# A change to a kernel

A Trainium2 kernel in raw Bass. Each change is traced through the code before it is run; then its result is given, and at the end why.

## The inputs

From the reference program:

~~~python
D_MODEL = 1024
BATCH = 1
SEQ = 1024
DEPTH = 1
N_META = 16
NORM_EPS = 1e-6
RWKV_HEADS = 16
RWKV_HEAD_DIM = 64
RWKV_WIDTH = RWKV_HEADS * RWKV_HEAD_DIM
DECAY_LORA = 64
AAA_LORA = 64
GATE_LORA = 128
RWKV_GN_EPS = 64e-5
RWKV_COLS = 3 * RWKV_WIDTH + DECAY_LORA + AAA_LORA + GATE_LORA
DIFF_HEADS = 8
DIFF_HEAD_DIM = 64
DIFF_V_DIM = 2 * DIFF_HEAD_DIM
DIFF_QK_WIDTH = DIFF_HEADS * 2 * DIFF_HEAD_DIM
DIFF_V_WIDTH = DIFF_HEADS * DIFF_V_DIM
DIFF_COLS = 2 * DIFF_QK_WIDTH + DIFF_V_WIDTH
ROPE_THETA = 500000.0
ROPE_DIM = DIFF_HEAD_DIM // 4
Q_BLOCK = 128
GATE_COLS = 2 * D_MODEL
IN_COLS = RWKV_COLS + DIFF_COLS + GATE_COLS
N_GROUPS = 4
EXPERTS_PER_GROUP = 8
N_EXPERTS = N_GROUPS * EXPERTS_PER_GROUP
TOP_K = 2
EXPERT_FF = 512
MOE_BLOCK = 128
kernel_name = 'hybrid_rwkv7_diffattn_hmoe'
~~~

The reference program's inputs, by name, type and shape:

~~~text
x: float32 [1, 1024, 1024]
meta_tokens: float32 [16, 1024]
norm1_w: float32 [1, 1024]
w_in: float32 [1, 1024, 8448]
rwkv_mu: float32 [1, 3328]
rwkv_w0: float32 [1, 1024]
rwkv_w2: float32 [1, 64, 1024]
rwkv_a0: float32 [1, 1024]
rwkv_a2: float32 [1, 64, 1024]
rwkv_g2: float32 [1, 128, 1024]
rwkv_k_k: float32 [1, 1024]
rwkv_k_a: float32 [1, 1024]
rwkv_r_k: float32 [1, 16, 64]
rwkv_ln_w: float32 [1, 1024]
rwkv_ln_b: float32 [1, 1024]
q_norm_w: float32 [1, 64]
k_norm_w: float32 [1, 64]
lambda_q1: float32 [1, 64]
lambda_k1: float32 [1, 64]
lambda_q2: float32 [1, 64]
lambda_k2: float32 [1, 64]
diff_subln_w: float32 [1, 128]
w_branch_rwkv: float32 [1, 1024, 1024]
w_branch_diff: float32 [1, 1024, 1024]
w_out: float32 [1, 1024, 1024]
norm2_w: float32 [1, 1024]
router_group_w: float32 [1, 1024, 4]
router_group_b: float32 [1, 4]
router_expert_w: float32 [1, 1024, 32]
router_expert_b: float32 [1, 32]
expert_w_gate: float32 [1, 32, 1024, 512]
expert_w_up: float32 [1, 32, 1024, 512]
expert_w_down: float32 [1, 32, 512, 1024]
~~~

## The kernel

This version passes the check below. Parts that the changes do not touch are left out, as marked.

~~~python
import math
from contextlib import ExitStack
import numpy as np
import concourse.bass as bass
from concourse import mybir
F32 = mybir.dt.float32
F32R = mybir.dt.float32r
I32 = mybir.dt.int32
U32 = mybir.dt.uint32
ALU = mybir.AluOpType
ACT = mybir.ActivationFunctionType
AX = mybir.AxisListType
META, SEQ, D = 16, 1024, 1024
T = META + SEQ
TT = 104
NT = T // TT
# ... lines 17 to 26 left out
ROPE, THETA = DD // 4, 500000.0
OPEN = 16
# ... lines 29 to 33 left out
    def __init__(self, eng, sem, start=0):
        self.eng, self.sem, self.n = eng, sem, start
# ... lines 36 to 40 left out
    def sb(name, shape, dt=F32):
        return st.enter_context(nc.sbuf_tensor(name, shape, dt))
# ... lines 43 to 45 left out
    def sem(name, first=OPEN):
        sems.append((nc.alloc_semaphore(name), first))
        return sems[-1][0]
# ... lines 49 to 56 left out
def constants(nc, c):
    with ExitStack() as st:
        sb, ps, sem, begin = scope(nc, st)
        zeroed = sem("ident_zeroed")
        block = begin()
        @block.gpsimd
        def _(pool):
            nc.gpsimd.memset(c.eps[:], EPS).then_inc(zeroed, 1)
            nc.gpsimd.memset(c.ident[:], 0.0).then_inc(zeroed, 1)
            pool.wait_ge(zeroed, 2 + OPEN)
            nc.gpsimd.affine_select(out=c.ident[:], in_=c.ident[:], compare_op=ALU.not_equal, fill=1.0,
                                    base=0, pattern=[[-1, 128]], channel_multiplier=1).then_inc(zeroed, 1)
            pool.wait_ge(zeroed, 3 + OPEN)
def norm1(nc, c):
    with ExitStack() as st:
        sb, ps, sem, begin = scope(nc, st)
# ... lines 73 to 94 left out
        def _(sp):
# ... lines 96 to 99 left out
            with sp.Fori(1, NT // 2) as i:
                for s in range(2):
                    sp.wait_ge(h_used, 2 * i + s - 1 + OPEN)
                    sp.dma_start(h[:, s, :], c.x[0, bass.ds((2 * i + s) * TT - META, TT), :]).then_inc(h_in[s], 16)
        @block.scalar
        def _(act):
            with act.Fori(0, NT // 2) as i:
                for s in range(2):
                    act.wait_ge(h_in[s], 16 * i + (32 if s == 0 else 16) + OPEN)
                    nc.scalar.activation(sq[:], h[:, s, :], ACT.Square,
                                         accum_out=ms[:, s:s + 1]).then_inc(sq_done, 1)
                    act.wait_ge(sq_done, 2 * i + s + 1 + OPEN)
                    nc.scalar.activation(rs[:, s:s + 1], ms[:, s:s + 1], ACT.Sqrt, bias=c.eps[0:TT, :],
                                         scale=1.0 / D).then_inc(rs_done, 1)
                    act.wait_ge(scaled, 4 * i + 2 * s + 2 + OPEN)
                    nc.scalar.copy(c.uH[:, :, bass.ds((2 * i + s) * TT, TT)], v[:, s]).then_inc(high, 1)
        @block.vector
        def _(dve):
            dve.wait_ge(w_in, 16 + OPEN)
            with dve.Fori(0, NT // 2) as i:
                for s in range(2):
# ... lines 121 to 133 left out
                    here = bass.ds((2 * i + s) * TT, TT)
# ... lines 135 to 137 left out
        def _(pe):
            with pe.Fori(0, NT // 2) as i:
                for s in range(2):
                    pe.wait_ge(u_done, 2 * i + s + 1 + OPEN)
                    pe.wait_ge(scaled, 4 * i + OPEN)
                    for k in range(KD):
                        last = nc.tensor.transpose(pt[:, s, k // 4, (k % 4) * TT:(k % 4 + 1) * TT],
                                                   u[:, s, k::KD], c.ident[0:TT, 0:TT])
                    last.then_inc(t_done, 1)
def project_features(nc, c):
    with ExitStack() as st:
        sb, ps, sem, begin = scope(nc, st)
# ... lines 150 to 161 left out
        zeroed = sem("pf_zeroed")
# ... lines 163 to 167 left out
        def _(pool):
            nc.gpsimd.memset(zero[:], 0.0).then_inc(zeroed, 1)
        @block.sync
        def _(sp):
            for s in range(2):
                sp.dma_start(w[:, s], w_v[:, :, s * 128:s * 128 + 128]).then_inc(w_ready[s], 16)
            sp.wait_ge(zeroed, 1 + OPEN)
            with sp.Fori(NE, NBLK) as n:
                sp.dma_start(c.yD[bass.ds(n * SLOTS, SLOTS), :], zero[:]).then_inc(cleared, 16)
            for lo, hi, shift in ((1, RI, 0), (RI, RI + GI, GATE_COL - RWKV_COLS)):
                with sp.Fori(lo, hi) as i:
                    for s in range(2):
                        sp.wait_ge(low[s], i + OPEN)
                        sp.dma_start(w[:, s], w_v[:, :, bass.ds((2 * i + s) * 128 + shift, 128)]).then_inc(w_ready[s], 16)
# ... lines 182 to 201 left out
        def split_high(act, s, i):
            act.wait_ge(w_ready[s], 16 * i + 16 + OPEN)
            act.wait_ge(product[s], i + OPEN)
            nc.scalar.copy(wH[:, s], w[:, s]).then_inc(high[s], 1)
# ... lines 206 to 209 left out
        def _(act):
            split_high(act, 0, 0)
            split_high(act, 1, 0)
            with act.Fori(0, RI + GI) as i:
                read_out(act, 0, i)
                nc.scalar.copy(ev[:, 0, :].rearrange("p (n t) -> p n t", n=NCOL),
                               acc[:, 0, :, 0:CW]).then_inc(copied[0], 1)
                for s in range(2):
                    act.wait_ge(copied[s], i + 1 + OPEN)
                    split_high(act, s, i + 1)
                    act.dma_start(c.pT[bass.ds(2 * i + s, 1)].rearrange("o p t -> (o p) t"),
# ... lines 221 to 233 left out
def project_heads(nc, c):
    NB = 2 * D // 512
    G = 512 // DD
    with ExitStack() as st:
        sb, ps, sem, begin = scope(nc, st)
# ... lines 239 to 254 left out
        tp = ps("ph_tp", [128, 2, 512])
# ... lines 256 to 268 left out
        turned = sem("ph_turned")
# ... lines 270 to 275 left out
        U = 2 * NT
# ... lines 277 to 279 left out
        def _(sp):
# ... lines 281 to 284 left out
            with sp.Fori(0, NB + 2) as i:
                sp.wait_ge(low, i + OPEN)
                sp.dma_start(w[:], w_v[:, :, bass.ds(i * 512 + DIFF_COL, 512)]).then_inc(w_ready, 16)
# ... lines 288 to 293 left out
        def split_high(act, b, blk):
            act.wait_ge(w_ready, 16 * blk + 16 + OPEN)
            nc.scalar.copy(wH[:, b], w[:]).then_inc(high, 1)
# ... lines 297 to 300 left out
        def _(pe):
            def turn(i, u):
                pe.wait_ge(roped, U * i + u + 1 + OPEN)
                pe.wait_ge(staged, (U * i + u) // 1 - 1 + OPEN) if u >= 2 else pe.wait_ge(staged, U * i + OPEN)
                for k in range(4):
                    last = nc.tensor.transpose(tp[:, u % 2, k * TT:(k + 1) * TT],
                                               qn[:, u % 2, k * 128:(k + 1) * 128], c.ident[0:TT, 0:TT])
                last.then_inc(turned, 1)
            with pe.Fori(0, NI) as i:
                for u in range(U):
                    b, t = divmod(u, NT)
# ... lines 312 to 315 left out
                    if u >= 1:
                        turn(i, u - 1)
                turn(i, U - 1)
            pe.wait_ge(normed, QK + OPEN)
            for u in range(U):
                b, t = divmod(u, NT)
# ... lines 322 to 327 left out
        def _(act):
            def stage(i, u):
                b, t = divmod(u, NT)
                act.wait_ge(turned, U * i + u + 1 + OPEN)
                if t == 0:
                    act.wait_ge(stored[b], 16 * i + OPEN)
                nc.scalar.copy(stg[:, b, :, t * TT:(t + 1) * TT],
                               tp[:, u % 2, 0:4 * TT].rearrange("p (k t) -> p k t", k=4)).then_inc(staged, 1)
                if t == NT - 1:
                    act.wait_ge(staged, U * i + u + 1 + OPEN)
                    act.dma_start(c.qkT[bass.ds(8 * i + 4 * b, 4)].rearrange("k p t -> p k t"),
# ... lines 339 to 341 left out
            with act.Fori(0, NI) as i:
                for u in range(U):
# ... lines 344 to 349 left out
                    nc.scalar.activation(rs[:, s, :], ms[:, s, :], ACT.Sqrt, bias=c.eps[0:TT, :],
# ... lines 351 to 356 left out
            for u in range(U):
                b, t = divmod(u, NT)
# ... lines 359 to 361 left out
                nc.scalar.copy(vst[:, u % 2, :], acc[:, u % 2, :]).then_inc(v_copied, 1)
# ... lines 363 to 367 left out
        def _(dve):
# ... lines 369 to 373 left out
            for part in range(2):
                with dve.Fori(part * (NI // 2), (part + 1) * (NI // 2)) as i:
                    ch = Chain(dve, vec, 2 * U * i)
                    for u in range(U):
# ... lines 378 to 383 left out
                        if u >= 2:
                            dve.wait_ge(turned, U * i + u - 1 + OPEN)
                        else:
                            dve.wait_ge(turned, U * i + OPEN)
# ... lines 388 to 395 left out
        def _(pool):
            pool.wait_ge(tables, 64 + OPEN)
            with pool.Fori(0, NI) as i:
                ch = Chain(pool, rope_step, 3 * U * i)
                for u in range(U):
                    b, t = divmod(u, NT)
                    pool.wait_ge(normed, U * i + u + 1 + OPEN)
                    q3 = qn[:, u % 2, :].rearrange("p (g d) -> p g d", g=G)
                    h = ROPE // 2
                    cs = cos[:, t, :].unsqueeze(1).to_broadcast([TT, G, ROPE])
                    sn = sin[:, t, :].unsqueeze(1).to_broadcast([TT, G, ROPE])
                    ch(nc.gpsimd.tensor_tensor(ra[:], q3[:, :, 0:ROPE], cs, ALU.mult))
                    ch(nc.gpsimd.tensor_tensor(rb[:, :, 0:h], q3[:, :, h:ROPE], sn[:, :, 0:h], ALU.mult))
                    ch(nc.gpsimd.tensor_tensor(rb[:, :, h:ROPE], q3[:, :, 0:h], sn[:, :, h:ROPE], ALU.mult))
                    nc.gpsimd.tensor_tensor(q3[:, :, 0:ROPE], ra[:], rb[:], ALU.add).then_inc(roped, 1)
                    pool.wait_ge(roped, U * i + u + 1 + OPEN)
# ... lines 412 to 418 stand in the diff
        lams = sb("at_lams", [TT, 4, DD])
        lj = sb("at_lj", [TT, 2, DD])
        ls = sb("at_ls", [TT, 2])
        le = sb("at_le", [TT, 2])
        nlam = sb("at_nlam", [TT, 1])
        nmx = sb("at_nmx", [TT, 2, 2])
# ... lines 425 to 431 stand in the diff
        osq = sb("at_osq", [TT, 128])
        S = [ps(f"at_S{n}", [TT, 1536]) for n in range(2)]
        tp = ps("at_tp", [TT, 512])
        pv = ps("at_pv", [TT, 512])
        tables = sem("at_tables")
        lam_sum = sem("at_lam_sum")
# ... lines 438 to 443 stand in the diff
        maxed = [sem(f"at_maxed{n}") for n in range(2)]
        exped = [sem(f"at_exped{n}") for n in range(2)]
        mixed = sem("at_mixed")
        turned = sem("at_turned")
        moved = sem("at_moved")
        pv_done = sem("at_pv_done")
        o_done = sem("at_o_done")
        squared = sem("at_squared")
# ... lines 452 to 454 left out
        U = 2 * NT
        GR = [-(-(t + 1) // 4) for t in range(NT)]
        BEFORE = [sum(GR[u2 % NT] for u2 in range(u)) for u in range(U + 1)]
        NG = BEFORE[U]
        @block.sync
        def _(sp):
            for j, src in enumerate((c.lambda_q1, c.lambda_k1, c.lambda_q2, c.lambda_k2)):
                sp.dma_start(lams[:, j, :], src.to_broadcast([TT, DD])).then_inc(tables, 16)
# ... lines 463 to 469 stand in the diff
        def _(pool):
            nc.gpsimd.memset(mask[:], 0.0).then_inc(mask_made, 1)
# ... lines 472 to 521 stand in the diff
            for j in range(2):
                nc.vector.tensor_tensor_reduce(out=lj[:, j, :], in0=lams[:, 2 * j, :], in1=lams[:, 2 * j + 1, :],
                                               scale=1.0, scalar=0.0, op0=ALU.mult, op1=ALU.add,
                                               accum_out=ls[:, j:j + 1]).then_inc(lam_sum, 1)
            dve.wait_ge(lam_exp, 1 + OPEN)
            LAMBDA0 = 0.8 - 0.6
            ch = Chain(dve, vec)
            ch(nc.vector.tensor_tensor(nlam[:], le[:, 1:2], le[:, 0:1], ALU.subtract))
            ch(nc.vector.tensor_scalar(nlam[:], nlam[:], -LAMBDA0, None, ALU.add))
            dve.wait_ge(mask_made, 2 + OPEN)
            def maxima(i, u, ch):
                t = u % NT
                for n in range(2):
                    dve.wait_ge(scored[n], U * i + u + 1 + OPEN)
                    ch(nc.vector.tensor_tensor(S[n][:, t * TT:(t + 1) * TT], S[n][:, t * TT:(t + 1) * TT],
                                               mask[:], ALU.add))
                    nc.vector.tensor_reduce(nmx[:, u % 2, n:n + 1], S[n][:, 0:(t + 1) * TT], AX.X, ALU.max,
                                            negate=True).then_inc(maxed[n], 1)
            def mix(i, u, ch):
# ... lines 541 to 550 stand in the diff
                dve.wait_ge(pv_done, U * i + u + 1 + OPEN)
                dve.wait_ge(stored[s], 16 * (U // 2 * i + u // 2) + OPEN)
# ... lines 553 to 574 stand in the diff
                act.dma_start(c.oD[t, :, bass.ds((2 * i + u // NT) * 128, 128)], o[:, u % 2, :]).then_inc(stored[u % 2], 16)
# ... lines 576 to 594 stand in the diff
SUB = 13
DECAY = math.exp(-0.5)
GN_EPS = 64e-5
def rwkv(nc, c):
    with ExitStack() as st:
        sb, ps, sem, begin = scope(nc, st)
        x3 = sb("rw_x3", [128, 3, T + 1])
        d3 = sb("rw_d3", [128, 3, T])
        m2 = sb("rw_m2", [128, 2, T])
        v = sb("rw_v", [128, 2, T])
        lo = sb("rw_lo", [128, 2, T])
# ... lines 606 to 647 left out
        R = sb("rw_R", [TT, 128])
        Uu = sb("rw_U", [TT, 128])
        S = sb("rw_S", [128, 2, 128])
# ... lines 651 to 666 left out
        PIECES = ((0, 352), (352, 704), (704, T))
# ... lines 668 to 740 left out
        def _(sp):
# ... lines 742 to 753 left out
            def load(p, f):
                sp.wait_ge(prep_dve, len(DV) * p + OPEN)
                for j in range(3):
                    sp.dma_start(x3[:, j, 1:T + 1], c.pT[bass.ds(f + 8 * j, 1)].rearrange("o p t -> (o p) t")).then_inc(x_in, 16)
                fs = bass.ds(f * 128, 128)
# ... lines 759 to 763 left out
            def store(n):
                sp.wait_ge(gn_dve, 8 * n + 8 + OPEN)
                sp.dma_start(c.yrT[bass.ds(n, 1)].rearrange("o p t -> (o p) t"), yw[:]).then_inc(y_out, 16)
# ... lines 767 to 774 left out
            load(NF, 0)
            store(NF - 1)
            sp.wait_ge(g2_in, 16 * (NF + 1) + OPEN)
            sp.wait_ge(y_out, 16 * NF + OPEN)
        mm, tr = nc.tensor.matmul, nc.tensor.transpose
        half = lambda h: slice(64 * h, 64 * h + 64)
        chunk = lambda t: slice(t * TT, (t + 1) * TT)
        @block.tensor
# ... lines 783 to 789 stand in the diff
                dve_ge = lambda k: pe.wait_ge(sdve[ln], SD * (5 * p + t // 2) + k + OPEN)
                act_ge = lambda k: pe.wait_ge(sact[ln], SA * (5 * p + t // 2) + k + OPEN)
                if n == 1:
                    if ln == 1:
                        pe.wait_ge(sdve[0], SD * (5 * p + t // 2) + 1 + OPEN)
                    else:
                        pe.wait_ge(sdve[1], SD * (5 * p + t // 2 - 1) + 1 + OPEN) if t > 0 else pe.wait_ge(sdve[1], SD * 5 * p + OPEN)
                    if t == 0:
# ... lines 798 to 808 left out
                elif n == 3:
                    for j in range(2):
                        for h in range(2):
                            mm(bank[0:TT, bq, j * 128 + 64 * h:j * 128 + 64 * h + 64], bkz[:, z, h, j, chunk(t)],
                               c.ident[:, half(h)], start=True, stop=True)
                    last = tr(bank[0:TT, bq, 256:384], v[:, z, chunk(t)], c.ident[:])
# ... lines 815 to 837 left out
                elif n == 10:
                    dve_ge(6)
                    for h in range(2):
                        mm(at(bx, 0, h), Nn[:, ln, 1, h, :], Q[:, ln, 1, h, :], start=True, stop=True)
                        mm(at(bx, 1, h), Q[:, ln, 1, h, :], Nn[:, ln, 1, h, :], start=True, stop=True)
                        last = tr(at(bq, 0, h), Q[:, ln, 1, h, :], c.ident[0:TT, 0:TT])
# ... lines 844 to 861 left out
                elif n == 14:
                    dve_ge(10)
                    for h in range(2):
                        last = tr(at(bq, 0, h), G[:, ln, 1, h, :], c.ident[0:TT, 0:TT])
                last.then_inc(spe[ln], 1)
            def seq(p, z, t, q):
                C = NT * p + t
                m, ln = (NT * z + t) % 4, t % 2
                vv = lambda h: tok[:, m, 2, half(h)]
                o = lambda k, h=None: bank[0:TT, 6, 128 * k:128 * (k + 1)] if h is None else bank[0:TT, 6, 128 * k + 64 * h:128 * k + 64 * h + 64]
                if q == 1:
# ... lines 873 to 875 left out
                    pe.wait_ge(seq_act, 3 * C + OPEN)
                    for h in range(2):
                        last = mm(o(0, h), M4[:, m, h, 2, :], vv(h), start=(t == 0 or h == 0), stop=(t == 0), skip_group_check=t > 0)
                    if t > 0:
                        last = mm(o(0), kr[:, z, 0, chunk(t)], S[:, t % 2, :], start=False, stop=True, skip_group_check=True)
                elif q == 2:
                    pe.wait_ge(seq_act, 3 * C + 1 + OPEN)
                    for h in range(2):
                        last = mm(o(1, h), MT[:, m, h, :], R[:, half(h)], start=True, stop=True)
                elif q == 3:
                    pe.wait_ge(seq_act, 3 * C + 2 + OPEN)
# ... lines 887 to 890 left out
                else:
# ... lines 892 to 895 left out
                    for h in range(2):
                        mm(o(2, h), M4[:, m, h, 1, :], Uu[:, half(h)], start=(t == 0 or h == 0), stop=False, skip_group_check=t > 0)
                        last = mm(o(2, h), M4[:, m, h, 3, :], vv(h), start=False, stop=(t == 0), skip_group_check=t > 0)
                    if t > 0:
                        last = mm(o(2), kr[:, z, 1, chunk(t)], S[:, t % 2, :], start=False, stop=True, skip_group_check=True)
                last.then_inc(seq_pe, 1)
            def wide_piece(p, z, what):
# ... lines 903 to 911 left out
                lo_, hi = PIECES[j]
                out = bank[:, 7, 0:hi - lo_]
                if kind == "w":
                    pe.wait_ge(wa_in, 32 * p + 32 + OPEN)
                    last = mm(out, wa[0:64, :], lo[0:64, 0, lo_:hi], start=True, stop=True)
                elif kind == "a":
                    last = mm(out, wa[64:128, :], lo[64:128, 0, lo_:hi], start=True, stop=True)
                elif kind == "g":
                    pe.wait_ge(g2_in, 16 * p + 16 + OPEN)
                    last = mm(out, g2[:], lo[:, 1, lo_:hi], start=True, stop=True)
                elif kind == "ss":
                    pe.wait_ge(prep_act, ac(p, "kk2"))
                    last = mm(out, ones[:], kn[:, lo_:hi], start=True, stop=True)
                elif kind == "bs":
                    pe.wait_ge(prep_dve, dv(p, "rk"))
                    last = mm(out, ones[:], d3[:, 0, lo_:hi], start=True, stop=True)
                else:
                    pe.wait_ge(gn_dve, 8 * p + 6 + OPEN)
                    for t in range(4 * j, min(4 * j + 4, NT)):
                        last = tr(bank[:, 7, (t % 4) * TT:(t % 4 + 1) * TT],
                                  Yq[:, t // 5, 2 * (t % 5):2 * (t % 5) + 2, :].rearrange("p h d -> p (h d)"), c.ident[0:TT, 0:TT])
                last.then_inc(wide_done[k], 1)
            pe.wait_ge(consts, 13 * 16 + OPEN)
            tr(bank[:, 5, 0:NR], rows_[:], c.ident[0:NR, 0:NR]).then_inc(par_turned, 1)
# ... lines 936 to 942 left out
        def _(act):
            act.wait_ge(pre, 3 + OPEN)
            nc.scalar.activation(lo[0:64, 0, :], lo[0:64, 0, :], ACT.Tanh).then_inc(lora, 1)
            nc.scalar.activation(lo[:, 1, :], lo[:, 1, :], ACT.Sigmoid).then_inc(lora, 1)
            def solve(p, z, t, n):
# ... lines 948 to 955 left out
                if n in what:
                    act.wait_ge(spe[ln], PEN * (5 * p + t // 2) + PE_STEPS.index(n) + 1 + OPEN)
                    nc.scalar.copy(*what[n]).then_inc(sact[ln], 1)
            def seq(p, z, t, q):
                C = NT * p + t
# ... lines 961 to 964 left out
                elif q == 2:
                    act.wait_ge(seq_pe, k + 2 + OPEN)
                    nc.scalar.copy(Uu[:], bank[0:TT, 6, 128:256]).then_inc(seq_act, 1)
                elif q == 4:
                    act.wait_ge(seq_pe, k + (4 if t < NT - 1 else 3) + OPEN)
                    nc.scalar.copy(Y[:, z, 2 * t:2 * t + 2, :].rearrange("p h d -> p (h d)"),
                                   bank[0:TT, 6, 256:384]).then_inc(seq_act, 1)
            def wide_piece(p, z, what):
# ... lines 973 to 976 left out
                lo_, hi = PIECES[j]
                src = bank[:, 7, 0:hi - lo_]
                act.wait_ge(wide_done[k], 3 * p + j + 1 + OPEN)
                if kind in "wa":
# ... lines 981 to 983 left out
                    ins = nc.scalar.activation(dst[:, lo_:hi], src, ACT.Sigmoid, bias=pf[:, z, b:b + 1])
                elif kind == "g":
                    ins = nc.scalar.copy(g[:, lo_:hi], src)
                elif kind == "ss":
                    ins = nc.scalar.activation(kn[:, lo_:hi], src, ACT.Sqrt)
                else:
# ... lines 990 to 993 left out
                    ins = nc.scalar.activation(yw[:, 4 * j * TT:4 * j * TT + n], bank[:, 7, 0:n], ACT.Identity,
                                               scale=pf[:, z, LN_W:LN_W + 1], bias=pf[:, z, LN_B:LN_B + 1])
                ins.then_inc(wide_read[k], 1)
            def prep(p, z, name):
# ... lines 998 to 1001 left out
                elif name == "P":
                    act.wait_ge(prep_dve, dv(p, "lpr"))
                    nc.scalar.activation(P[:], run[:], ACT.Exp, scale=-DECAY).then_inc(prep_act, 1)
                elif name == "Pp":
                    if not isinstance(p, int):
                        act.wait_ge(y_out, 16 * (p - 1) + OPEN)
                    nc.scalar.activation(Pp[:], sw[:], ACT.Exp, scale=-DECAY).then_inc(prep_act, 1)
                elif name == "Pi":
                    act.wait_ge(prep_dve, dv(p, "kkn"))
                    nc.scalar.activation(Pi[:], run[:], ACT.Exp, scale=DECAY).then_inc(prep_act, 1)
            def gn(p, z, k):
# ... lines 1013 to 1017 left out
                elif k == "norm":
                    act.wait_ge(gn_dve, 8 * p + 4 + OPEN)
                    nc.scalar.activation(gs[:, 2, :], gs[:, 1, :], ACT.Sqrt, bias=geps[0:TT, :], scale=1.0 / RD).then_inc(gn_act, 1)
# ... lines 1021 to 1025 left out
        def _(pool):
            tt = nc.gpsimd.tensor_tensor
            for z in range(2):
                for h in range(2):
                    nc.gpsimd.memset(bkz[half(1 - h), z, h], 0.0).then_inc(made_pool, 1)
            pool.wait_ge(made_pool, 4 + OPEN)
            def prep(p, z, name):
# ... lines 1033 to 1036 left out
                else:
# ... lines 1038 to 1044 left out
                    tt(bkz[half(h), z, h, "bk".index(name[0]), :], src[half(h)], Pi[half(h)], ALU.mult).then_inc(prep_pool, 1)
# ... lines 1046 to 1049 left out
        def _(dve):
# ... lines 1051 to 1056 left out
            for h in range(2):
                nc.vector.memset(ones[half(h), half(h)], 1.0).then_inc(made, 1)
# ... lines 1059 to 1067 left out
            for j in range(2):
                stt(out=lo[:, j, :], in0=d3[:, j, :], scalar=lmu[:, j:j + 1], in1=x3[:, j, 1:T + 1],
                    op0=ALU.mult, op1=ALU.add).then_inc(pre, 1)
            dve.wait_ge(pre, 3 + OPEN)
            def solve(p, z, t, n):
# ... lines 1073 to 1088 left out
                elif n == 6:
                    own(1)
                    tt(Q[:, ln, 0], M4[:, m, :, 0, :], c.ident[0:TT, 0:TT].unsqueeze(1).to_broadcast([TT, 2, TT]),
# ... lines 1092 to 1103 left out
            def seq(p, z, t, q):
                if q == 3 and t < NT - 1:
# ... lines 1106 to 1110 left out
                    else:
                        dve.wait_ge(seq_dve, (NT - 1) * p + t + OPEN)
                        tt(St[:], bank[:, 6, 384:512], S[:, t % 2, :], ALU.add).then_inc(seq_add, 1)
                    dve.wait_ge(seq_add, (NT - 1) * p + t + 1 + OPEN)
                    stt(out=S[:, (t + 1) % 2, :], in0=St[:], scalar=end, in1=ones[:], op0=ALU.mult,
                        op1=ALU.mult).then_inc(seq_dve, 1)
            def wide_piece(p, z, what):
                kind, j = what
                if kind == "bs":
                    k = KINDS.index(kind)
                    lo_, hi = PIECES[j]
                    dve.wait_ge(wide_done[k], 3 * p + j + 1 + OPEN)
                    tt(bon[:, lo_:hi], bank[:, 7, 0:hi - lo_], v[:, z, lo_:hi], ALU.mult).then_inc(wide_read[k], 1)
            def prep(p, z, name):
                q = lambda n: pf[:, z, n:n + 1]
                w = lambda *names: [dve.wait_ge(prep_dve, dv(p, x)) for x in names]
                if name == "pf":
                    ins = nc.vector.tensor_copy(pf[:, z], par[:, :, bass.ds(p, 1)].rearrange("p n o -> p (n o)"))
# ... lines 1129 to 1155 left out
                elif name[:3] == "rec":
                    t = int(name[3:])
                    w("kmax")
                    part = slice(t * T // RC, (t + 1) * T // RC)
# ... lines 1160 to 1212 left out
NG, EG = 4, 8
NE = NG * EG
# ... lines 1215 to 1219 left out
def merge_branches(nc, c):
    with ExitStack() as st:
        sb, ps, sem, begin = scope(nc, st)
# ... lines 1223 to 1239 left out
        turned = sem("mb_turned")
        moved = sem("mb_moved")
# ... lines 1242 to 1248 left out
        def _(sp):
# ... lines 1250 to 1253 left out
            with sp.Fori(1, NT // 2) as i:
                for s in range(2):
                    sp.wait_ge(turned, 2 * i + s - 1 + OPEN)
                    sp.dma_start(o[:, s, :], c.oD[bass.ds(2 * i + s, 1)].rearrange("o p d -> (o p) d")).then_inc(o_in[s], 16)
            with sp.Fori(0, KD) as i:
                for s, src in enumerate((c.w_branch_rwkv, c.w_branch_diff)):
                    sp.wait_ge(product[s], i + OPEN)
                    sp.dma_start(w[:, s], src.rearrange("o (k p) f -> p (o k) f", p=128)[:, :, bass.ds(i * 128, 128)]).then_inc(w_in[s], 16)
                    sp.wait_ge(gated[s], i + OPEN)
                    sp.dma_start(gt[:, s, :], c.pT[bass.ds(i + RT + 8 * s, 1)].rearrange("o p t -> (o p) t")).then_inc(g_in[s], 16)
        @block.scalar
        def _(act):
            nc.scalar.activation(rs[:], c.o_ms[:].rearrange("p t h -> p (t h)"), ACT.Sqrt, bias=c.eps[0:TT, :],
                                 scale=1.0 / 128).then_inc(rs_done, 1)
            with act.Fori(0, NT) as i:
                act.wait_ge(turned, i + 1 + OPEN)
                nc.scalar.copy(oT[:, :, bass.ds(i * TT, TT)].rearrange("p (b k) t -> p b k t", b=2),
                               bank[:, 0:2, 0:4 * TT].rearrange("p b (k t) -> p b k t", k=4)).then_inc(moved, 1)
# ... lines 1272 to 1302 left out
        def _(pe):
            with pe.Fori(0, NT // 2) as i:
                for s in range(2):
                    pe.wait_ge(vec, 4 * i + 2 * s + 4 + OPEN)
                    pe.wait_ge(moved, 2 * i + s + OPEN)
# ... lines 1308 to 1310 left out
                    last.then_inc(turned, 1)
            pe.wait_ge(moved, NT + OPEN)
# ... lines 1313 to 1322 left out
def output_and_route(nc, c):
    NR = NG + NE
    with ExitStack() as st:
        sb, ps, sem, begin = scope(nc, st)
# ... lines 1327 to 1341 left out
        squared = sem("or_squared")
# ... lines 1343 to 1345 left out
        turned = sem("or_turned")
        moved = sem("or_moved")
# ... lines 1348 to 1353 left out
        def _(sp):
# ... lines 1355 to 1358 left out
            sp.dma_start(wr[:, :, 0:NG], c.router_group_w.rearrange("o (k p) e -> p (o k) e", p=128)).then_inc(w_in, 16)
            sp.dma_start(wr[:, :, NG:NR], c.router_expert_w.rearrange("o (k p) e -> p (o k) e", p=128)).then_inc(w_in, 16)
# ... lines 1361 to 1375 left out
        def _(pe):
            def route(t):
                s = t % 2
                pe.wait_ge(normed, t + 1 + OPEN)
                if t >= 1:
                    pe.wait_ge(moved, t + OPEN)
# ... lines 1382 to 1384 left out
                last.then_inc(turned, 1)
                pe.wait_ge(moved, t + 1 + OPEN)
# ... lines 1387 to 1405 left out
        def _(dve):
            dve.wait_ge(w_in, 64 + OPEN)
            ch = Chain(dve, vec)
            for t in range(NT):
# ... lines 1410 to 1416 left out
                if t >= 2:
                    dve.wait_ge(turned, t - 1 + OPEN)
# ... lines 1419 to 1422 left out
        def _(act):
            def move(t):
                s = t % 2
                act.wait_ge(turned, t + 1 + OPEN)
                nc.scalar.copy(uT[:, s, :].rearrange("p (b n) -> p b n", b=2), bank[:, 4:6, 0:4 * TT]).then_inc(moved, 1)
                act.wait_ge(logits, t + 1 + OPEN)
                nc.scalar.copy(c.logits[:, t, :], bank[0:TT, 6, 0:NR]).then_inc(kept, 1)
            for t in range(NT):
                s = t % 2
                act.wait_ge(added, t + 1 + OPEN)
                nc.scalar.activation(sq[:], h[:, s, :], ACT.Square, accum_out=ms[:, s:s + 1]).then_inc(squared, 1)
                act.wait_ge(squared, t + 1 + OPEN)
# ... lines 1435 to 1439 left out
def dispatch(nc, c):
    with ExitStack() as st:
        sb, ps, sem, begin = scope(nc, st)
        bias = sb("di_bias", [TT, NG + NE])
# ... lines 1444 to 1475 left out
        def _(sp):
            sp.dma_start(bias[:, 0:NG], c.router_group_b.to_broadcast([TT, NG])).then_inc(b_in, 16)
            sp.dma_start(bias[:, NG:], c.router_expert_b.to_broadcast([TT, NE])).then_inc(b_in, 16)
# ... lines 1479 to 1506 left out
        def _(act):
            act.wait_ge(shifted, 1 + OPEN)
            nc.scalar.activation(ge[:], ge[:], ACT.Exp).then_inc(g_exp, 1)
            act.wait_ge(shifted, 2 + OPEN)
            nc.scalar.activation(sm[:, E2, :], sm[:, DF, :], ACT.Exp).then_inc(e2_exp, 1)
# ... lines 1512 to 1586 left out
def experts(nc, c):
    with ExitStack() as st:
        sb, ps, sem, begin = scope(nc, st)
# ... lines 1590 to 1605 left out
        gu_done, opened, silu, mixed = sem("ex_gu_done"), sem("ex_opened"), sem("ex_silu"), sem("ex_mixed")
# ... lines 1607 to 1637 left out
        def _(pool):
            def gather(s, n, times):
                pool.dma_start(idx[:, s:s + 1], c.slotD[bass.ds(n * SLOTS, SLOTS), :].bitcast(U32)).then_inc(idx_in[s], 16)
                pool.wait_ge(idx_in[s], 16 * times + 16)
                pool.sem_inc(asked, 1)
                pool.indirect_dma_start(x[:, s, :], None, c.u2D, bass.IndirectOffsetOnAxis(ap=idx[:, s:s + 1], axis=0)).then_inc(gathered[s], 16)
# ... lines 1644 to 1653 left out
        def turn_x(pe, s, n, times):
            pe.wait_ge(gathered[s], 16 * times + 16)
# ... lines 1656 to 1659 left out
        def gate_up(pe, s, n, times):
            pe.wait_ge(x_moved, n + 1 + OPEN)
            pe.wait_ge(wgu_in[s], 32 * times + 32 + OPEN)
            pe.wait_ge(mixed, n + OPEN)
# ... lines 1664 to 1668 left out
        def turn_h(pe, s, n, times):
            pe.wait_ge(mixed, n + 1 + OPEN)
# ... lines 1671 to 1673 left out
        def project(pe, s, n, times):
            pe.wait_ge(h_moved, n + 1 + OPEN)
            pe.wait_ge(wd_in[s], 16 * times + 16 + OPEN)
# ... lines 1677 to 1704 left out
        def move_x(act, s, n):
            act.wait_ge(x_turned, n + 1 + OPEN)
            nc.scalar.copy(xT[:, s].rearrange("p (b k) t -> p b (k t)", b=2), bank[:, 0:2, :]).then_inc(x_moved, 1)
# ... lines 1708 to 1710 left out
        def move_h(act, n):
            act.wait_ge(h_turned, n + 1 + OPEN)
            nc.scalar.copy(hT[:].rearrange("p k t -> p (k t)"), bank[:, 4, :]).then_inc(h_moved, 1)
        def move_y(eng, s, n, times, o):
            eng.wait_ge(down, n + 1 + OPEN)
            eng.wait_ge(y_out[s], 16 * times + OPEN)
            copy = nc.scalar.copy if o == 0 else nc.vector.tensor_copy
            copy(y[:, s, o * 512:(o + 1) * 512], bank[:, 5 + o, :]).then_inc(y_moved[o], 1)
        def store_y(act, s, n):
            for o in range(2):
                act.wait_ge(y_moved[o], n + 1 + OPEN)
            act.dma_start(c.yD[bass.ds(n * SLOTS, SLOTS), :], y[:, s, :]).then_inc(y_out[s], 16)
# ... lines 1723 to 1755 left out
        def mix(dve, n):
            dve.wait_ge(opened, n + 1 + OPEN)
            dve.wait_ge(h_turned, n + OPEN)
            nc.vector.tensor_tensor(hid[:], bank[:, 2, :], sg[:], ALU.mult).then_inc(silu, 1)
            dve.wait_ge(silu, n + 1 + OPEN)
            nc.vector.tensor_tensor(hid[:], bank[:, 3, :], hid[:], ALU.mult).then_inc(mixed, 1)
# ... lines 1762 to 1773 left out
def combine(nc, c):
    with ExitStack() as st:
        sb, ps, sem, begin = scope(nc, st)
# ... lines 1777 to 1780 left out
        half = sem("co_half")
# ... lines 1782 to 1791 left out
        def _(pool):
            for t in range(NT):
                if t >= 2:
                    pool.wait_ge(summed, t - 1 + OPEN)
                for j in range(2):
                    pool.indirect_dma_start(y[:, t % 2, j, :], None, c.yD,
                                            bass.IndirectOffsetOnAxis(ap=c.sidx[:, j, t:t + 1], axis=0)).then_inc(y_in[t % 2][j], 16)
        @block.vector
        def _(dve):
            for t in range(NT):
# ... lines 1802 to 1804 left out
                nc.vector.scalar_tensor_tensor(out=h[:, s, :], in0=y[:, s, 0, :], scalar=c.gate[:, 0, t:t + 1], in1=h[:, s, :],
                                               op0=ALU.mult, op1=ALU.add).then_inc(half, 1)
                dve.wait_ge(half, t + 1 + OPEN)
# ... lines 1808 to 1861 left out
    c.qkT = dram("s_qkT", [2 * DH, 128, T])
# ... lines 1863 to 1871 left out
        sb = lambda name, shape, dt=F32: st.enter_context(nc.sbuf_tensor(name, shape, dt))
        c.ident = sb("ident", [128, 128])
# ... lines 1874 to 1903 left out
def rope_tables():
    half = ROPE // 2
# ... lines 1906 to 1934 left out
~~~

## The check

Each version is built for the chip and then run in the instruction-level simulator with its race detector on. The run must end, and the outputs must be finite and agree with the reference within bounds. A version can fail by a data race, a semaphore race, a deadlock, NaN or inf, wrong values, a read of memory that it has not written, or a refusal by the build. The simulator fills memory that was never written with NaN and refuses most reads of bytes that still belong to an earlier tile.

## Change 1, to the kernel above

~~~diff
--- before.py
+++ after.py
@@ -412,7 +412,7 @@
 def attention(nc, c):
     with ExitStack() as st:
         sb, ps, sem, begin = scope(nc, st)
-        q = sb("at_q", [128, 2, T])
+        q = sb("at_q", [128, 2, 2, T])
         k = sb("at_k", [128, 2, T])
         v = sb("at_v", [TT, 2, NT, 128])
         mask = sb("at_mask", [TT, TT])
@@ -425,7 +425,7 @@
         den = sb("at_den", [TT, 2, 2])
         rden = sb("at_rden", [TT, 2, 2])
         rel = sb("at_rel", [TT, 2])
-        e = sb("at_e", [TT, 2, T])
+        e = sb("at_e", [TT, 2, 2, T])
         a = sb("at_a", [TT, 2, T])
         aT = sb("at_aT", [TT, 2, 4 * TT])
         o = sb("at_o", [TT, 2, 128])
@@ -438,6 +438,7 @@
         lam_exp = sem("at_lam_exp")
         vec = sem("at_vec")
         mask_made = sem("at_mask_made")
+        zeroed = sem("at_zeroed")
         loaded = [sem(f"at_loaded{s}") for s in range(2)]
         head_done = [sem(f"at_head_done{s}") for s in range(2)]
         scored = [sem(f"at_scored{n}") for n in range(2)]
@@ -463,7 +464,9 @@
             with sp.Fori(0, NI) as i:
                 for s in range(2):
                     sp.wait_ge(head_done[s], i + OPEN)
-                    sp.dma_start(q[:, s, :], c.qkT[bass.ds(2 * i + s, 1)].rearrange("o p t -> (o p) t")).then_inc(loaded[s], 16)
+                    for n in range(2):
+                        half = slice(64 * n, 64 * n + 64)
+                        sp.dma_start(q[half, s, n, :], c.qkT[bass.ds(2 * i + s, 1), half].rearrange("o p t -> (o p) t")).then_inc(loaded[s], 16)
                     sp.dma_start(k[:, s, :], c.qkT[bass.ds(2 * i + s + DH, 1)].rearrange("o p t -> (o p) t")).then_inc(loaded[s], 16)
                     sp.dma_start(v[:, s], c.vD[:, :, bass.ds((2 * i + s) * 128, 128)].rearrange("n p d -> p n d")).then_inc(loaded[s], 16)
         @block.gpsimd
@@ -472,50 +475,62 @@
             pool.wait_ge(mask_made, 1 + OPEN)
             nc.gpsimd.affine_select(out=mask[:], in_=mask[:], compare_op=ALU.is_ge, fill=-3.0e38,
                                     base=0, pattern=[[-1, TT]], channel_multiplier=1).then_inc(mask_made, 1)
+            pool.wait_ge(mask_made, 2 + OPEN)
+            for n in range(2):
+                nc.gpsimd.memset(q[64 - 64 * n:128 - 64 * n, :, n, :], 0.0).then_inc(zeroed, 1)
+                pool.wait_ge(zeroed, n + 1 + OPEN)
         @block.tensor
         def _(pe):
-            def scores(i, u):
+            def scores(i, u, n):
                 s, t = divmod(u, NT)
-                if t == 0:
-                    pe.wait_ge(loaded[s], 48 * i + 48 + OPEN)
-                for n in range(2):
-                    pe.wait_ge(exped[n], U * i + u + OPEN)
-                    keys = (t + 1) * TT
-                    for lo in range(0, keys, 512):
-                        hi = min(lo + 512, keys)
-                        last = nc.tensor.matmul(S[n][:, lo:hi], q[64 * n:64 * n + 64, s, t * TT:(t + 1) * TT],
-                                                k[64 * n:64 * n + 64, s, lo:hi], start=True, stop=True)
-                    last.then_inc(scored[n], 1)
+                if t == 0 and n == 0:
+                    pe.wait_ge(loaded[s], 64 * i + 64 + OPEN)
+                pe.wait_ge(exped[n], U * i + u + OPEN)
+                keys = (t + 1) * TT
+                for lo in range(0, keys, 512):
+                    hi = min(lo + 512, keys)
+                    last = nc.tensor.matmul(S[n][:, lo:hi], q[:, s, n, t * TT:(t + 1) * TT], k[:, s, lo:hi],
+                                            start=True, stop=True)
+                last.then_inc(scored[n], 1)
+            def turn(i, u, g):
+                t = u % NT
+                if g == 0:
+                    pe.wait_ge(mixed, U * i + u + 1 + OPEN)
+                pe.wait_ge(moved, NG * i + BEFORE[u] + g + OPEN)
+                for j in range(4 * g, min(4 * g + 4, t + 1)):
+                    last = nc.tensor.transpose(tp[:, (j % 4) * TT:(j % 4 + 1) * TT],
+                                               a[:, u % 2, j * TT:(j + 1) * TT], c.ident[0:TT, 0:TT])
+                last.then_inc(turned, 1)
+            def times(i, u, g):
+                s, t = divmod(u, NT)
+                pe.wait_ge(moved, NG * i + BEFORE[u] + g + 1 + OPEN)
+                if g == 0:
+                    pe.wait_ge(o_done, U * i + u + OPEN)
+                for j in range(4 * g, min(4 * g + 4, t + 1)):
+                    last = nc.tensor.matmul(pv[:, 0:128], aT[:, (BEFORE[u] + g) % 2, (j % 4) * TT:(j % 4 + 1) * TT],
+                                            v[:, s, j, :], start=(j == 0), stop=(j == t))
+                if g == GR[t] - 1:
+                    last.then_inc(pv_done, 1)
             def values(i, u):
                 s, t = divmod(u, NT)
-                pe.wait_ge(mixed, U * i + u + 1 + OPEN)
-                def turn(g):
-                    pe.wait_ge(moved, NG * i + BEFORE[u] + g + OPEN)
-                    for j in range(4 * g, min(4 * g + 4, t + 1)):
-                        last = nc.tensor.transpose(tp[:, (j % 4) * TT:(j % 4 + 1) * TT],
-                                                   a[:, u % 2, j * TT:(j + 1) * TT], c.ident[0:TT, 0:TT])
-                    last.then_inc(turned, 1)
-                def times(g):
-                    pe.wait_ge(moved, NG * i + BEFORE[u] + g + 1 + OPEN)
-                    if g == 0:
-                        pe.wait_ge(squared, U * i + u + OPEN)
-                    for j in range(4 * g, min(4 * g + 4, t + 1)):
-                        last = nc.tensor.matmul(pv[:, 0:128], aT[:, (BEFORE[u] + g) % 2, (j % 4) * TT:(j % 4 + 1) * TT],
-                                                v[:, s, j, :], start=(j == 0), stop=(j == t))
-                    if g == GR[t] - 1:
-                        last.then_inc(pv_done, 1)
-                for g in range(GR[t]):
-                    turn(g)
-                    times(g)
+                for g in range(1, GR[t] + 1):
+                    if g < GR[t]:
+                        turn(i, u, g)
+                    times(i, u, g - 1)
                 if t == NT - 1:
                     pe.wait_ge(pv_done, U * i + u + 1 + OPEN)
                     pe.sem_inc(head_done[s], 1)
+            pe.wait_ge(zeroed, 2 + OPEN)
             with pe.Fori(0, NI) as i:
-                for u in range(U):
-                    scores(i, u)
-                    if u >= 1:
-                        values(i, u - 1)
-                values(i, U - 1)
+                for u in range(U + 2):
+                    if u < U:
+                        scores(i, u, 0)
+                    if u >= 2:
+                        turn(i, u - 2, 0)
+                    if u < U:
+                        scores(i, u, 1)
+                    if u >= 2:
+                        values(i, u - 2)
         @block.vector
         def _(dve):
             dve.wait_ge(tables, 64 + OPEN)
@@ -541,10 +556,11 @@
                 t, s = u % NT, u % 2
                 for n in range(2):
                     dve.wait_ge(exped[n], U * i + u + 1 + OPEN)
+                dve.wait_ge(o_done, U * i + u - 1 + OPEN)
                 ch(nc.vector.reciprocal(rden[:, s, :], den[:, s, :]))
                 ch(nc.vector.tensor_scalar(rel[:, s:s + 1], rden[:, s, 1:2], den[:, s, 0:1], nlam[:], ALU.mult, ALU.mult))
-                nc.vector.scalar_tensor_tensor(out=a[:, s, 0:(t + 1) * TT], in0=e[:, 1, 0:(t + 1) * TT],
-                                               scalar=rel[:, s:s + 1], in1=e[:, 0, 0:(t + 1) * TT],
+                nc.vector.scalar_tensor_tensor(out=a[:, s, 0:(t + 1) * TT], in0=e[:, s, 1, 0:(t + 1) * TT],
+                                               scalar=rel[:, s:s + 1], in1=e[:, s, 0, 0:(t + 1) * TT],
                                                op0=ALU.mult, op1=ALU.add).then_inc(mixed, 1)
             def outs(i, u):
                 s = u % 2
@@ -553,22 +569,27 @@
                 nc.vector.tensor_scalar(o[:, s, :], pv[:, 0:128], rden[:, s, 0:1], None, ALU.mult).then_inc(o_done, 1)
             with dve.Fori(0, NI) as i:
                 ch = Chain(dve, vec, 4 * U * i + 2)
-                for u in range(U):
-                    maxima(i, u, ch)
-                    if u >= 1:
-                        outs(i, u - 1)
-                    mix(i, u, ch)
-                outs(i, U - 1)
+                for u in range(U + 2):
+                    if u < U:
+                        maxima(i, u, ch)
+                    if 1 <= u <= U:
+                        mix(i, u - 1, ch)
+                    if u >= 2:
+                        outs(i, u - 2)
         @block.scalar
         def _(act):
             act.wait_ge(lam_sum, 2 + OPEN)
             nc.scalar.activation(le[:], ls[:], ACT.Exp).then_inc(lam_exp, 1)
-            def move(i, u):
-                t = u % NT
-                for g in range(GR[t]):
-                    n = min(4, t + 1 - 4 * g) * TT
-                    act.wait_ge(turned, NG * i + BEFORE[u] + g + 1 + OPEN)
-                    nc.scalar.copy(aT[:, (BEFORE[u] + g) % 2, 0:n], tp[:, 0:n]).then_inc(moved, 1)
+            def exps(i, u, n):
+                t, s = u % NT, u % 2
+                act.wait_ge(maxed[n], U * i + u + 1 + OPEN)
+                act.wait_ge(mixed, U * i + u - 1 + OPEN)
+                nc.scalar.activation(e[:, s, n, 0:(t + 1) * TT], S[n][:, 0:(t + 1) * TT], ACT.Exp,
+                                     bias=nmx[:, s, n:n + 1], accum_out=den[:, s, n:n + 1]).then_inc(exped[n], 1)
+            def move(i, u, g):
+                n = min(4, u % NT + 1 - 4 * g) * TT
+                act.wait_ge(turned, NG * i + BEFORE[u] + g + 1 + OPEN)
+                nc.scalar.copy(aT[:, (BEFORE[u] + g) % 2, 0:n], tp[:, 0:n]).then_inc(moved, 1)
             def square(i, u):
                 t = u % NT
                 act.wait_ge(o_done, U * i + u + 1 + OPEN)
@@ -576,19 +597,17 @@
                 nc.scalar.activation(osq[:], o[:, u % 2, :], ACT.Square,
                                      accum_out=c.o_ms[:, t, bass.ds(2 * i + u // NT, 1)]).then_inc(squared, 1)
             with act.Fori(0, NI) as i:
-                for u in range(U):
-                    t = u % NT
-                    for n in range(2):
-                        act.wait_ge(maxed[n], U * i + u + 1 + OPEN)
-                        act.wait_ge(mixed, U * i + u + OPEN)
-                        nc.scalar.activation(e[:, n, 0:(t + 1) * TT], S[n][:, 0:(t + 1) * TT], ACT.Exp,
-                                             bias=nmx[:, u % 2, n:n + 1],
-                                             accum_out=den[:, u % 2, n:n + 1]).then_inc(exped[n], 1)
-                    if u >= 1:
-                        move(i, u - 1)
-                        square(i, u - 1)
-                move(i, U - 1)
-                square(i, U - 1)
+                for u in range(U + 2):
+                    if u < U:
+                        exps(i, u, 0)
+                    if u >= 2:
+                        move(i, u - 2, 0)
+                    if u < U:
+                        exps(i, u, 1)
+                    if u >= 2:
+                        for g in range(1, GR[(u - 2) % NT]):
+                            move(i, u - 2, g)
+                        square(i, u - 2)
             act.wait_ge(squared, NI * U + OPEN)
             for s in range(2):
                 act.wait_ge(stored[s], 16 * NI * U // 2 + OPEN)
@@ -783,7 +802,6 @@
         def _(pe):
             last_wide = [None]
             def solve(p, z, t, n):
-                C = NT * p + t
                 ln, m = t % 2, (NT * z + t) % 4
                 bx, bq = 2 + 2 * ln, 3 + 2 * ln
                 at = lambda b, k, h: bank[0:TT, b, (2 * k + h) * TT:(2 * k + h + 1) * TT]
~~~

### Trace

1. The diff, in order.
 - `q` becomes `[128, 2, 2, T]` and `e` becomes `[TT, 2, 2, T]`; each grows by 8320 B per partition.
 - A semaphore `at_zeroed` is added.
 - Sync loads `q` as two 64-partition halves, so `loaded[s]` takes four DMAs.
 - Pool zeroes the other halves of `q`.
 - PE splits `scores` by `n`, contracts over 128 partitions, runs `values` two units behind, and waits `o_done` instead of `squared` before writing `pv`.
 - DVE runs `mix` one unit behind and `outs` two behind, with a new `o_done` wait in `mix`.
 - ACT splits `exps` and `move`, relaxes the `mixed` wait by one, and runs `move` and `square` two behind.
 - In `rwkv`, the PE `solve` loses `C = NT * p + t`.

2. Are all bytes of `q` written before the first matmul? For n=0 the DMA fills partitions 0:64 and the memset `q[64 - 64 * n:128 - 64 * n, :, n, :]` fills 64:128. For n=1 these are 64:128 and 0:64. Both `s` are covered by the memset. Later reloads touch only `q[half, s, n, :]`, so the zeros last. `pe.wait_ge(zeroed, 2 + OPEN)` and the count `64 * i + 64` (four DMAs of 16) order both writers. Zero rows against finite `k` rows leave each 64-row product unchanged. The starts 0 and 64, and the matmul's 128 x 104 by at most 512, are legal; Pool writes only SBUF.

3. Can a reload overtake a reader? `head_done[s]` is incremented after PE waits `pv_done` for the unit with t=9. The Trainium skill's TensorE page says MATMULs start and complete in program order, so the earlier score reads of `q`, `k` are finished too. The next four DMAs of that `s` start only then, so `loaded[s]` mixes no two rounds.

4. First trips, i=0, OPEN dropped. PE runs scores(0,0), scores(0,1); at u=1, each scores(1,n) needs `exped[n]` 1; at u=2 comes scores(2,0), turn(0,0), scores(2,1), values(0). ACT exps(0,n) waits `mixed` -1, exps(1,n) waits 0, exps(2,n) waits 1. DVE does maxima(0); maxima(1), mix(0); maxima(2), mix(1), outs(0). exps(2,0) gets `mixed` 1 from mix(0) in DVE slot 1, so the start moves.

5. A middle trip, u=11: could PE, DVE and ACT form a cycle? PE turn(9,0) needs `mixed` 10, from mix(9) in DVE slot 10. It also needs `moved` up to `BEFORE[9]`, from ACT slot 10. scores(11,1) needs `exped[1]` 11, from ACT slot 10. DVE maxima(11) does n=0 first, so exps(11,0) can run before scored[1]. ACT move(9,0) needs turn(9,0), which stands before scores(11,1) on PE. exps(11,1) does not depend on values(9). outs(9) needs `pv_done` 10, after all moves of unit 9; square(9) then takes `o_done` 10. times(9,0) needs `o_done` 9, from outs(8) in DVE slot 10. No edge points to a later slot.

6. The drain: slot 20 gives turn(18,0) and values(18), mix(19), outs(18); slot 21 gives unit 19 and outs(19). For the next i, `o_done` is awaited at `U * i - 1` and `mixed` at the same count, both already reached. The vec chain still advances 4 per unit (two in `maxima`, two in `mix`), 80 per i, matching `4 * U * i + 2`.

7. Double buffers. exps(u) overwrites `e[:, s]` and `den[:, s]` after `mixed` u-1, that is after mix(u-2). `a[:, s]` and `rden[:, s]` are overwritten by mix(u) after `o_done` u-1, so outs(u-2) and the transposes of u-2 are past. `nmx` is rewritten after `scored[n]`, which PE issues only after `exped[n]` reached u. `S[n]` is guarded by the same wait.

8. Is `aT` overwritten early now that turn(g) precedes times(g-1)? With three groups PE runs turn 0, turn 1, times 0, turn 2, times 1, times 2. move(2) reuses slot 0 after turn 2, which follows times 0; TensorE's order closes it. The next unit's turn 0 follows every times. `GR` sums to 18 per head, so NG=36. `tp` is protected by the `moved` wait in each turn.

9. What did the removed `squared` wait protect? `pv` is read only by `outs`, so `o_done` suffices there. But `square` also reads `o[:, s]` and writes `osq`. Its DMA is issued before the Square activation, so `stored[s]` alone does not prove that activation finished. Does outs(u) overwrite `o` under square(u-2)? outs(u) waits `pv_done` u+1, whose matmuls wait for ACT's move(u,...). On ACT, square(u-2) and square(u-1) both stand before move(u,0).

10. The link needed is that move(u,0)'s completion implies the older Square's completion. The skill's PSUM page calls the ScalarE queue strict FIFO, and says engine-attached updates fire on completion. It does not state completion order for ScalarE in so many words. Between square(u-2) and move(u,0) stand several activations and cross-engine waits, so a physical overlap is implausible. The `osq` overwrite by square(u) follows `o_done` u+1 and rests on the same link with square(u-1). This stays the weakest edge, since a strict detector wanting a `squared` wait could object.

11. Space and names. `S` takes three banks each, `tp` and `pv` one each: eight, unchanged. SBUF growth is 16640 B in `attention`, whose printed tiles are near 68 KB; the full total cannot be formed because persistent tiles are left out. `half` is local to the sync function. `C` in PE `solve` has no use in its printed lines; some of its lines are left out.

12. Forecast: counts, operands and loop order close on the printed lines, and no cycle appears. The riskiest access is outs(u) writing `o` after the `squared` wait went; it is closed by `pv_done`, through `moved`, with ScalarE taking instructions in FIFO order. A pass is expected, with a data race on `o` or `osq` the main residual risk.

Verdict before the run: it passes the check (chance of passing: 80 in 100).

### Result

The version passed the check.

## Why change 1 passed

A near version failed with a data race:

~~~text
RaceCondition: Single-core race (core 0)
WRITE(at_rden) without proper synchronization with prior op READ(at_rden) which is DVE instruction #443, but this WRITE is only synchronized with DVE instructions through #441.
Prior Instruction I-4362 : DVE TensorScalarPtr wait:S[at_stored1]>=R[DVE_tmp_4331] out=[dt.float32@at_o_set+128:[[256, 104], [1, 128]]] in=[dt.float32@at_pv_set:[[512, 104], [1, 128]], dt.float32@at_rden_set+2:[[4, 104], [1, 1]]] op0=AluOpType.mult reverse0=False op1=AluOpType.bypass reverse1=False apply_transpose=False is_tensor_scalar_addr=False is_scalar_tensor_tensor=False is_tensor_tensor_scan=False negate_second_output=False  update:S[at_o_done]++1
[cut]
~~~

From that version to this one:

~~~diff
--- before.py
+++ after.py
@@ -557,4 +557,5 @@
                 for n in range(2):
                     dve.wait_ge(exped[n], U * i + u + 1 + OPEN)
+                dve.wait_ge(o_done, U * i + u - 1 + OPEN)
                 ch(nc.vector.reciprocal(rden[:, s, :], den[:, s, :]))
                 ch(nc.vector.tensor_scalar(rel[:, s:s + 1], rden[:, s, 1:2], den[:, s, 0:1], nlam[:], ALU.mult, ALU.mult))
~~~

`mix` writes `rden[:, s, :]`, and the last reader of that slot is `outs` two units earlier, on the same engine. The loop runs `mix(i, u - 1, ch)` before `outs(i, u - 2)`, so `outs(u-2)` stands one slot ahead of `mix(u)`. The read increments only `o_done`, not `vec`. In most slots `maxima` stands between the two, and its chained adds wait on a `vec` step issued after that read. Slot 20 has no `maxima`, so nothing stands between `outs(17)` and `mix(19)`. That this slot is the one that raced is inferred, since the body of `Chain` is left out.

The rule comes from the message: DVE program order does not count as synchronization, so the write must be tied to the read's completion. `dve.wait_ge(o_done, U * i + u - 1 + OPEN)` does that, since `outs(u-2)` makes exactly that increment.

The near version lacks only this line. Its message names a WRITE of `at_rden` against a READ by DVE instruction #443, covered only through #441. The reader is the `TensorScalarPtr` that updates `at_o_done` and reads `at_rden_set+2`, the s=1 slot: `outs`. The message does not print the writer, which is likely the `reciprocal` of `mix(19)`. Then #441, #442 and #443 fit the `tensor_scalar` and `scalar_tensor_tensor` of `mix(18)` and the read of `outs(17)`.

Before the change `mix(u-1)`, with its own `vec` steps, stood between `outs(u-2)` and `mix(u)` in every trip, and there was an indirect link as well. ACT's `square(i, u - 1)` waited `o_done` one trip ahead of the exps whose `exped[n]` `mix` awaits. With `move` and `square` two units behind, `square(u-2)` follows `exps(i, u, 1)`, so `exped` no longer carries it.

The Trainium skill's VectorE page names only read-after-write as an unsafe same-engine data hazard; whether this write-after-read would harm a chip was not tried.

The trace in hindsight. The forecast was right. Step 7 decided it: "`rden[:, s]` are overwritten by mix(u) after `o_done` u-1", the guard whose absence raced in the near version. It did not note that the move of `square` had removed the older protection through `exped`, nor that slot 20, listed in step 6, has no `maxima` between the read and the write and so depends on that guard.

The slot numbers, the 36 groups, the 80 chain steps and the eight banks recount correctly. Step 11's "near 68 KB" is high: the printed tiles sum to 67,052 bytes.

Step 12 named `o` and `osq` as the main residual risk. The pass settles that doubt for the checker: ordering through `pv_done`, `moved` and ACT's queue was accepted. It settles nothing about the chip. Step 6 rests on the left-out body of `Chain`, and step 11 on left-out persistent tiles.

To carry over. When a software pipeline is deepened, recheck each double-buffered small operand whose last reader is on the writer's own Vector engine. Find which semaphore that read increments and whether a wait before the next write still reaches it, directly or through another engine's moved instruction.
